# A change to a kernel

A Trainium2 kernel in raw Bass. Each change is traced through the code before it is run; then its result is given, and at the end why.

## The inputs

From the reference program:

~~~python
D_MODEL = 1024
BATCH = 1
SEQ = 1024
DEPTH = 2
GRID_W = 64
CTX_LEN = 256
HEAD_DIM = 64
GROUP_HEADS = 4
GROUP_WIDTH = GROUP_HEADS * HEAD_DIM
N_MIXERS = 4
MIX_WIDTH = N_MIXERS * GROUP_WIDTH
KV_HEADS = 2
KV_GROUPS = GROUP_HEADS // KV_HEADS
KV_WIDTH = KV_HEADS * HEAD_DIM
GDN_CONV = 3
GDN_CHUNK = 64
HGRN_CHUNK = 16
Q_BLOCK = 128
WINDOW = 128
ROPE_THETA = 10000.0
D_FF = 2816
FFN_CONV = 3
N_MOD = 6
EPS = 1e-6
NEG = -1e30
F32 = jnp.float32
IN_SIZES = (
    3 * GROUP_WIDTH,
    GROUP_WIDTH,
    2 * GROUP_HEADS,
    2 * GROUP_HEADS,
    GROUP_WIDTH,
    2 * KV_WIDTH,
    GROUP_WIDTH,
    2 * KV_WIDTH,
    GROUP_WIDTH,
    2 * GROUP_WIDTH,
    GROUP_WIDTH,
    GROUP_WIDTH,
)
IN_WIDTH = sum(IN_SIZES)
kernel_name = 'hybrid_parallel_heads_dit_block'
_drawn_inputs = setup_inputs
def setup_inputs(seed: int = 0) -> dict:
    key = jax.random.key(seed)
    ks = jax.random.split(key, 25)
    def normal(k, shape, scale):
        return jax.random.normal(k, shape, F32) * scale
    def gain(k, shape):
        return 1.0 + 0.05 * jax.random.normal(k, shape, F32)
    dt = jnp.exp(jax.random.uniform(ks[14], (DEPTH, 2, GROUP_HEADS), F32, math.log(1e-3), math.log(1e-1)))
    return {
        'x': normal(ks[0], (BATCH, SEQ, D_MODEL), 1.0),
        'c': normal(ks[1], (BATCH, D_MODEL), 1.0),
        'ctx': normal(ks[2], (BATCH, CTX_LEN, D_MODEL), 1.0),
        'c_ctx': normal(ks[3], (D_MODEL,), 1.0),
        'ada_w': normal(ks[4], (DEPTH, D_MODEL, N_MOD * D_MODEL), D_MODEL ** -0.5),
        'ada_b': normal(ks[5], (DEPTH, N_MOD * D_MODEL), 0.02),
        'norm_pre_mix': gain(ks[6], (DEPTH, D_MODEL)),
        'norm_post_mix': gain(ks[7], (DEPTH, D_MODEL)),
        'norm_pre_ffn': gain(ks[8], (DEPTH, D_MODEL)),
        'norm_post_ffn': gain(ks[9], (DEPTH, D_MODEL)),
        'w_in': normal(ks[10], (DEPTH, D_MODEL, IN_WIDTH), D_MODEL ** -0.5),
        'w_out': normal(ks[11], (DEPTH, MIX_WIDTH, D_MODEL), MIX_WIDTH ** -0.5),
        'gdn_conv_w': normal(ks[12], (DEPTH, GDN_CONV, 3 * GROUP_WIDTH), GDN_CONV ** -0.5),
        'gdn_a_log': jnp.log(jax.random.uniform(ks[13], (DEPTH, 2, GROUP_HEADS), F32, 1.0, 16.0)),
        'gdn_dt_bias': dt + jnp.log(-jnp.expm1(-dt)),
        'gdn_norm': gain(ks[15], (DEPTH, HEAD_DIM)),
        'attn_q_norm': gain(ks[16], (DEPTH, HEAD_DIM)),
        'attn_k_norm': gain(ks[17], (DEPTH, HEAD_DIM)),
        'swa_sink': normal(ks[18], (DEPTH, GROUP_HEADS), 0.5),
        'hgrn_lb_raw': normal(ks[19], (DEPTH, 2, GROUP_WIDTH), 0.5),
        'hgrn_norm': gain(ks[20], (DEPTH, HEAD_DIM)),
        'ffn_w_up': normal(ks[21], (DEPTH, D_MODEL, 2 * D_FF), D_MODEL ** -0.5),
        'ffn_conv_w': normal(ks[22], (DEPTH, FFN_CONV, 2 * D_FF), FFN_CONV ** -0.5),
        'ffn_conv_b': normal(ks[23], (DEPTH, 2 * D_FF), 0.02),
        'ffn_w_down': normal(ks[24], (DEPTH, D_FF, D_MODEL), D_FF ** -0.5),
    }
def setup_inputs(seed=0):
    import zlib
    import numpy as np
    out = dict(_drawn_inputs(seed))
    spreads = {}
    factors = {'gdn_norm': 2.953,
     'attn_q_norm': 8.0,
     'attn_k_norm': 8.0,
     'swa_sink': 59.076,
     'hgrn_lb_raw': 7.213,
     'hgrn_norm': 2.904,
     'ffn_conv_b': 4.096}
    for name, (base, spread) in spreads.items():
        noise = np.random.default_rng([zlib.crc32(name.encode()), seed]).standard_normal(out[name].shape)
        drawn = base * np.exp(spread * noise) if base else spread * noise
        out[name] = jnp.asarray(drawn.astype(out[name].dtype))
    for name, factor in factors.items():
        out[name] = (out[name] * factor).astype(out[name].dtype)
    return out
~~~

## The kernel

This version passes the check below. Parts that the changes do not touch are left out, as marked.

~~~python
from contextlib import ExitStack
import numpy as np
import concourse.bass as bass
from concourse import mybir
ALU = mybir.AluOpType
ACT = mybir.ActivationFunctionType
F32 = mybir.dt.float32
F32R = mybir.dt.float32r
U32 = mybir.dt.uint32
BF16 = mybir.dt.bfloat16
AX_X = mybir.AxisListType.X
P = 128
D_MODEL = 1024
SEQ = 1024
CTX = 256
T = SEQ + CTX
DEPTH = 2
HD = 64
H = 4
# ... lines 20 to 28 left out
T_HF, T_HI, T_BK, T_BV, T_CK, T_CV, T_GK, T_GV, T_GQ, T_Z, T_BQ, T_CQ, T_HQ, T_HG, T_BETA = (
# ... lines 30 to 32 left out
N_IN = 27
# ... lines 34 to 43 left out
V_KNORM = V_QNORM + 1
V_HNORM = V_KNORM + 1
V_ALOG = V_HNORM + 1
# ... lines 47 to 53 stand in the diff
N_BLOCKS = ITEM_START[1] + N_IN * ITEM[1]
# ... lines 55 to 62 stand in the diff
C_PAIR = C_NEG + 2 * HD
PAIRS = 6
C_BAND = C_PAIR + 2 * PAIRS * HD
# ... lines 66 to 72 stand in the diff
    i = np.arange(P)
    c = np.zeros((P, NC), np.float32)
# ... lines 75 to 83 stand in the diff
    c[:, C_CUM:C_CUM + HD] = e <= f
# ... lines 85 to 96 left out
    inv = (1.0 / (np.float32(10000.0) ** (np.arange(n_freq, dtype=np.float32) / np.float32(n_freq)))).astype(np.float32)
    pos = np.arange(SEQ)
    ang = np.concatenate([(pos // 64).astype(np.float32)[:, None] * inv,
# ... lines 100 to 106 stand in the diff
        self.nc = nc
        self.count = 0
        self.marks = []
        self.lent = {}
    def phase(self):
        self.count += 1
        self.lent = {}
        return ExitStack()
    def sb(self, stack, name, shape, dt=F32, side=None):
        return stack.enter_context(self.nc.sbuf_tensor(f"{name}_{self.count}", shape, dt, side=side))
    def twin(self, stack, name, shape):
        whole = self.sb(stack, name, shape)
        offset = self.nc.sbuf_base - 4 * int(np.prod(shape[1:]))
        return whole, self.nc.alloc_sbuf_tensor_at(f"{name}_rest_{self.count}", shape, F32R, offset=offset)
    def banks(self, stack, name, n):
        return stack.enter_context(self.nc.psum_tensor(f"{name}_{self.count}", [P, n * 512], F32))
    def sem(self, stack, name):
        return stack.enter_context(self.nc.semaphore(f"{name}_{self.count}"))
    def sems(self, stack, name, n):
        return [self.sem(stack, f"{name}{i}") for i in range(n)]
    def mark(self, name):
        if name not in self.lent:
            if len(self.lent) == len(self.marks):
                self.marks.append(Mark(self.sem(self.whole, f"mark{len(self.marks)}")))
            self.lent[name] = self.marks[len(self.lent)]
        return self.lent[name]
    def const(self, col, n=P):
        if col < N_BASE:
            return self.consts[:, col:col + n]
        return self.mix[:, col - N_BASE:col - N_BASE + n]
    def vec(self, col, n=1):
        return self.vecs[:, col:col + n]
# ... lines 139 to 142 left out
class Mark:
    def __init__(self, sem):
        self.sem, self.base = sem, 0
    def at(self, n):
        return self.base + n
def load_phase(k, a):
    with k.phase() as st:
        own_a, vecs_dve, diff_act, own_v = (k.sem(st, s) for s in ("own_a", "vecs_dve", "diff_act", "own_v"))
        vecs_in, x_in = k.sem(st, "vecs_in"), k.sem(st, "x_in")
        with k.nc.Block() as block:
            @block.sync
            def _(sp):
                sp.dma_start(k.all_vecs[:, :, :], a["vecs"]).then_inc(vecs_in, 16)
                sp.dma_start(k.consts[:, :], a["consts"][:, 0:N_BASE]).then_inc(x_in, 16)
                sp.dma_start(k.ada_b[:, :], a["ada_b"]).then_inc(x_in, 16)
                sp.dma_start(k.cond[:, :, :], a["cond_cols"]).then_inc(x_in, 16)
                for t in range(2):
                    sp.dma_start(k.xT[:, t, :], a["xT"][:, t, :]).then_inc(k.x_tiles[t].sem, 16)
                sp.wait_ge(x_in, 48)
                sp.sem_inc(x_in, -48)
# ... lines 163 to 227 left out
class Norm:
    def __init__(self, k, st, n, m_shift, m_scale, sq, acc, r, ps, spill=None, ada=None):
        self.k, self.n, self.m_shift, self.m_scale = k, n, m_shift, m_scale
        self.sq, self.acc, self.r, self.ps, self.spill, self.ada = sq, acc, r, ps, spill, ada
# ... lines 232 to 242 left out
    def close(self):
        if self.ada is not None:
            for m in self.ada_in + self.k.x_tiles:
                m.base += 16
            for m in (self.cond_done, self.ada_done, self.rows_done, self.turned):
                m.base += 1
# ... lines 249 to 359 left out
        for lo, w in SEGS:
# ... lines 361 to 381 left out
def split_products(pe, ps, w, rhs, n_k, n, ready=None):
# ... lines 383 to 392 left out
def input_projection_phase(k, a, layer):
    with k.phase() as st:
        w_hi = k.sb(st, "w_hi", [P, 2, KD, P], F32R)
        raw, w_lo = k.twin(st, "w_raw", [P, 2, KD, P])
        assert layer == 0 or k.nc.sbuf_base == k.factor_at
        out = k.sb(st, "rows", [P, 2, T])
        sq, acc = k.sb(st, "sq", [P, 2, T]), k.sb(st, "acc", [P, T])
        ps = [k.banks(st, f"ps{s}", 3) for s in range(2)]
# ... lines 401 to 415 left out
        if layer == 0:
            early = k.h[:, :, :].rearrange("p t n -> p (t n)").rearrange("p (i c) -> p i c", c=2 * D_MODEL)
            late = ada_w[:, :, :, :].rearrange("p s n c -> p s (n c)")
            extra = k.banks(st, "ada_sums", 2)
# ... lines 420 to 424 left out
        def load(sp, s, tile):
            sp.wait_ge(w_free[s], 1)
            sp.sem_inc(w_free[s], -1)
            sp.dma_start(raw[:, s], a["w_in"][layer, tile]).then_inc(w_in[s], 16)
# ... lines 429 to 464 left out
        def multiply(pe, s, n, ready=None):
# ... lines 466 to 518 left out
            def _(pe):
                if layer == 0:
                    norm.tensor(pe)
                multiply(pe, 0, T, (norm.even_pe, norm.odd_pe))
                with pe.Fori(0, whole_pairs) as i:
                    multiply(pe, 1, T)
                    multiply(pe, 0, T)
                with pe.Fori(0, pairs - whole_pairs) as i:
                    multiply(pe, 1, n_own)
                    multiply(pe, 0, n_own)
            @block.gpsimd
            def _(pool):
                norm.gpsimd(pool, lambda: None)
# ... lines 532 to 593 left out
        norm.close()
        centre_done.base += 6
        for m in (tap_done, side_done):
# ... lines 597 to 603 stand in the diff
        r = k.sb(st, "r", [P, 2, T])
        gated = k.sb(st, "gated", [P, 2, T])
        ps = [k.banks(st, f"ps{s}", 3) for s in range(2)]
        z_in, sq_done, sum_done, ln_done, root_done, gain_done, gated_done, closed = (
            k.mark(m) for m in "z_in sq_done sum_done ln_done root_done gain_done gated_done closed".split())
        with k.nc.Block() as block:
            @block.sync
# ... lines 611 to 616 stand in the diff
                for s in range(2):
                    act.activation(sq[:, s, 0:n], o[:, s, 0:n], ACT.Square).then_inc(sq_done.sem, 1)
                act.preload_act_table_set("natural_log_exp_and_others")
                for s in range(2):
                    act.wait_ge(sum_done.sem, sum_done.at(s + 1))
                    act.activation(r[:, s, 0:n], ps[s][:, 0:n], ACT.Ln, scale=1.0 / HD, bias=k.eps[:, 0:1]).then_inc(ln_done.sem, 1)
                    act.wait_ge(ln_done.sem, ln_done.at(s + 1))
                    act.activation(r[:, s, 0:n], r[:, s, 0:n], ACT.Exp, scale=-0.5).then_inc(root_done.sem, 1)
            @block.tensor
            def _(pe):
                for s in range(2):
                    pe.wait_ge(sq_done.sem, sq_done.at(s + 1))
                    for lo, w in SEGS[0:2 if n == SEQ else 3]:
                        mm = pe.matmul(ps[s][:, lo:lo + w], k.const(C_BLK), sq[:, s, lo:lo + w], start=True, stop=True)
                    mm.then_inc(sum_done.sem, 1)
            @block.vector
            def _(dve):
                for s in range(2):
                    dve.tensor_scalar(gated[:, s, 0:n], o[:, s, 0:n], k.vec(gain_col), None, ALU.mult).then_inc(gain_done.sem, 1)
# ... lines 636 to 639 left out
                for s in range(2):
                    dve.wait_ge(gated_done.sem, gated_done.at(s + 1))
                    dve.wait_ge(root_done.sem, root_done.at(s + 1))
                    dve.tensor_tensor(k.oT[:, oT_tile + s, 0:n], gated[:, s, 0:n], r[:, s, 0:n], ALU.mult).then_inc(closed.sem, 1)
# ... lines 644 to 649 left out
def gdn_rows_phase(k, qkv, bg):
    with k.phase() as st:
        sq = k.sb(st, "sq", [P, 4, T])
        ps = [k.banks(st, f"ps{s}", 3) for s in range(2)]
# ... lines 654 to 660 left out
        sq_done, pool_sq, sums_done, ln_done, root_done, unit_done = (
            k.mark(n) for n in "csq_done cpool_sq csums_done cln_done croot_done unit_done".split())
        g = slice(G_ROW, G_ROW + 2 * H)
        with k.nc.Block() as block:
            @block.sync
            def _(sp):
                for j in range(2):
                    sp.dma_start(qkv[:, j, :], k.rows[T_GDN[j]]).then_inc(rows_in[j].sem, 16)
                sp.dma_start(bg[:, :], k.rows[T_BETA][0:HD]).then_inc(gates_in.sem, 16)
                for j in range(2, 4):
                    sp.dma_start(qkv[:, j, :], k.rows[T_GDN[j]]).then_inc(rows_in[j].sem, 16)
                for j in range(4, 6):
                    sp.dma_start(qkv[:, j, :], k.rows[T_GDN[j]]).then_inc(values_in.sem, 16)
                sp.wait_ge(values_in.sem, values_in.at(32))
# ... lines 675 to 697 left out
            def _(pool):
                for j in range(2, 4):
                    pool.wait_ge(rows_in[j].sem, rows_in[j].at(16))
                    pool.tensor_tensor(sq[:, j, :], qkv[:, j, :], qkv[:, j, :], ALU.mult).then_inc(pool_sq.sem, 1)
# ... lines 702 to 745 left out
def gdn_mixer_phase(k, qkv, bg_rows, out, with_ctx):
    with k.phase() as st:
# ... lines 748 to 754 left out
        pair = [k.sb(st, f"pair{d}", [P, 2, 2, 2, HD]) for d in range(2)]
# ... lines 756 to 768 left out
        after = k.sb(st, "after", [P, 2, NT, H])
# ... lines 770 to 780 left out
        both = range(2)
# ... lines 782 to 804 left out
        y_done, vn_done, z_done, o_begun, o_done, state_done = (
# ... lines 806 to 1500 left out
def hgrn_mixer_phase(k, o, with_ctx):
    with k.phase() as st:
# ... lines 1503 to 1505 left out
        raw = k.sb(st, "raw", [P, 2, T])
# ... lines 1507 to 1518 left out
        both = range(2)
# ... lines 1520 to 1524 left out
        raw_in = [k.mark(f"raw_in{s}") for s in both]
        v_in, q_in = ([k.mark(f"{m}{a}") for a in range(2)] for m in ("v_in", "q_in"))
        sig_done, rows_done, clear_done, masks_done, zero_done = (
# ... lines 1528 to 1576 left out
        lv_merged, seen = {}, {True: 0, False: 0}
# ... lines 1578 to 1587 left out
        with k.nc.Block() as block:
            @block.sync
            def _(sp):
                for a in range(2):
                    for d in range(2):
                        if a:
                            sp.wait_ge(sig_done.sem, sig_done.at(d + 1))
                        sp.dma_start(raw[:, d, :], k.rows[T_HF + 2 * d + a]).then_inc(raw_in[d].sem, 16)
                    sp.dma_start(q[:, a, :], k.rows[T_HQ + a]).then_inc(q_in[a].sem, 16)
                    sp.dma_start(v[:, a, :], k.rows[T_HI + a]).then_inc(v_in[a].sem, 16)
                for a in range(2):
                    sp.wait_ge(v_in[a].sem, v_in[a].at(16))
# ... lines 1600 to 1663 left out
            def _(dve):
                def rows(a):
# ... lines 1666 to 1804 left out
            def _(pe):
# ... lines 1806 to 1841 left out
                def values(a):
                    pe.wait_ge(v_in[a].sem, v_in[a].at(16))
                    turns(3 * a, lambda c: v[:, a, c * P:(c + 1) * P])
# ... lines 1845 to 1917 left out
        for m, count in ((sig_done, 4), (rows_done, 4), (clear_done, 1), (masks_done, 1), (zero_done, 1),
                         (diag_in, 4), (started, 2), (queries_scaled, 24), (diag_done, 2 * len(widths)), (diag_read, 2 * len(widths)),
                         (step_done, 24), (lv_done, 24), (dve_merged, 20), (act_merged, 4), (turn_done, 18),
                         (turn_taken, 18), (add_done, 8), (tots_done, 12), (chunk_part, 4), (gathered, 24), (out_done, 4), (out_added, 4)):
# ... lines 1922 to 1979 stand in the diff
                    square(1)
                    factor(0)
# ... lines 1982 to 2047 stand in the diff
                def sums(j):
                    pe.wait_ge(sq_done.sem, sq_done.at(j + 1))
                    if j == 2:
                        pe.wait_ge(ln_done.sem, ln_done.at(1))
                    for lo, w in SEGS:
# ... lines 2053 to 2089 stand in the diff
        self.g, self.heads, self.first, self.width = g, heads, first, width
        self.units, self.maxima = units, maxima
def query_blocks(window, with_ctx):
    near_ctx = SEQ // P
# ... lines 2094 to 2117 left out
    if with_ctx:
        for g in range(2):
            units = [[(near_ctx + j, 2 * g + x, SEQ, CTX, CTX * x, CTX * x, ()) for x in range(2)] for j in range(2)]
# ... lines 2121 to 2127 stand in the diff
        negm = k.sb(st, "negm", [P, 3, 4])
        share = k.sb(st, "share", [HD, 2, 512])
        sinks = k.sb(st, "sinks", [P, 3, 512])
        scores = k.banks(st, "scores", 3)
# ... lines 2132 to 2154 left out
        def rows_after(n, i):
            if n + 1 >= count:
                return False
            if window:
# ... lines 2159 to 2164 stand in the diff
                    h, q, keys, bands, lo, hi = blocks[n].maxima[p]
# ... lines 2166 to 2205 left out
                def values(n, i):
# ... lines 2207 to 2236 left out
            def _(act):
# ... lines 2238 to 2245 left out
                def rows(n):
# ... lines 2247 to 2252 left out
                    if window:
                        if n >= 3:
                            act.wait_ge(den_done.sem, den_done.at(n - 2))
                        for e, h in enumerate(b.heads):
                            at = slice(e * b.width, (e + 1) * b.width)
                            ins = act.activation(sinks[HD:P, n % 3, at], mrow[o:o + HD, at], ACT.Exp,
                                                 scale=scale, bias=k.vecs[o:o + HD, V_SINK + h:V_SINK + h + 1])
                        ins.then_inc(sink_done.sem, 1)
# ... lines 2261 to 2267 stand in the diff
                for n in range(count):
# ... lines 2269 to 2277 left out
            def _(dve):
# ... lines 2279 to 2295 left out
                def rows(n):
# ... lines 2297 to 2302 left out
                    dve.tensor_tensor(place, mrow[o + 32:o + HD, 0:512].rearrange("p (a f) -> p a f", f=b.width),
                                      place.bitcast(F32), ALU.subtract).then_inc(mlo_done.sem, 1)
                def output(n):
                    b = blocks[n]
                    dve.wait_ge(pv_done.sem, pv_done.at(first_unit[n + 1]))
                    if window:
                        dve.wait_ge(sink_done.sem, sink_done.at(n + 1))
                        dve.tensor_tensor(share[:, n % 2, :], outs[n % 2][HD:P, 0:512], sinks[HD:P, n % 3, :],
                                          ALU.add).then_inc(den_done.sem, 1)
# ... lines 2312 to 2340 left out
        for m in (s1_done, max_done):
            m.base += 4 * count
        for m in (s2_done, prob_done, pv_done):
            m.base += first_unit[count]
        if window:
# ... lines 2346 to 2370 stand in the diff
        self.m_gate, self.m_shift, self.m_scale = m_gate, m_shift, m_scale
        self.y, self.sq1, self.sq2, self.acc1, self.acc2, self.r1, self.r2, self.sums = (
            y, sq1, sq2, acc1, acc2, r1, r2, sums)
        for m in self.names:
            k.mark(m)
    names = ("sq1_done acc1_done sum1_done ln1_done r1_done scaled x_added sq2_done acc2_done sum2_done ln2_done r2_done "
             "h_done hi_done lo_done").split()
    def mark(self, name):
        return self.k.mark(name)
# ... lines 2380 to 2383 left out
        lo, w = self.segs[s]
        return slice(lo, lo + w)
    def square1(self, act, s, p, src):
# ... lines 2387 to 2396 left out
        act.activation(into, src, ACT.Square).then_inc(sq1_done.sem, 1)
    def add1(self, dve, s, p):
# ... lines 2399 to 2401 left out
        if p:
# ... lines 2403 to 2405 left out
            dve.tensor_tensor(acc, acc, self.sq1[:, p % 2, 0:w], ALU.add).then_inc(acc1_done.sem, 1)
# ... lines 2407 to 2472 left out
        at = 256 * (s % 2)
# ... lines 2474 to 2501 left out
    def upper(self, act, s, t):
        h_done, hi_done = self.mark("h_done"), self.mark("hi_done")
# ... lines 2504 to 2506 left out
    def lower(self, dve, s, t):
        hi_done, lo_done = self.mark("hi_done"), self.mark("lo_done")
# ... lines 2509 to 2512 left out
    def close(self):
        n = len(self.segs)
        for name in self.names:
            per = {"acc1_done": 7, "acc2_done": 7, "sum1_done": 1, "ln1_done": 1, "r1_done": 1, "sum2_done": 1,
                   "ln2_done": 1, "r2_done": 1}.get(name, 8)
            self.k.mark(name).base += per * n
def segment_products(pe, place, w, rhs, cols, n_k, wait=None):
# ... lines 2520 to 2526 left out
def mix_out_ffn_phase(k, a, layer, n):
    with k.phase() as st:
# ... lines 2529 to 2531 left out
        tiles = range(KD)
# ... lines 2533 to 2543 left out
        ps = [k.banks(st, f"ps{s}", 3) for s in range(2)]
        spare = k.banks(st, "spare", 2)
        sums = [spare[:, 0:512], spare[:, 512:1024]]
        def over(name, shape, offset, dt=F32):
# ... lines 2548 to 2622 left out
        def sync_group(sp, j, first=False, last=False):
# ... lines 2624 to 2751 left out
        def vector_down(dve, first=False, last_group=False):
            def add(o, src, lo, hi):
# ... lines 2754 to 3124 left out
def build(nc, a):
    k = Chip(nc)
    with ExitStack() as st:
        k.whole = st
        k.rows = nc.dram_tensor("rows", (N_IN, P, T), F32).ap()
        k.x_dram = nc.dram_tensor("x_spilled", (P, KD, T), F32).ap()
        k.consts = k.sb(st, "consts", [P, N_BASE])
        k.all_vecs = k.sb(st, "vecs", [P, DEPTH, NV])
        k.ada_b = k.sb(st, "ada_b", [P, N_BLOCKS])
        k.all_mods = k.sb(st, "mods", [P, N_BLOCKS, 2])
# ... lines 3135 to 3140 stand in the diff
        k.all_sink = k.sb(st, "sink", [P, DEPTH, H])
# ... lines 3142 to 3144 left out
        for layer in range(DEPTH):
            with_ctx = layer < DEPTH - 1
            n = T if with_ctx else SEQ
            k.vecs, k.lb, k.expa, k.sink = (t[:, layer, :] for t in (k.all_vecs, k.all_lb, k.all_expa, k.all_sink))
            k.mods = k.all_mods[:, layer * N_MOD * KD:(layer + 1) * N_MOD * KD, :]
# ... lines 3150 to 3161 stand in the diff
                    k.count += 1
                    k.hi = k.sb(inner, "h_hi", [P, KD, T], F32R)
                    mix_out_ffn_phase(k, a, layer, n)
def layouts(x, c, ctx, c_ctx, ada_w, ada_b, norm_pre_mix, norm_post_mix, norm_pre_ffn, norm_post_ffn,
# ... lines 3166 to 3169 left out
    def tiles(w, n_k):
# ... lines 3171 to 3184 left out
    for l in range(DEPTH):
        w = w_in[l]
        qkv_z, beta, a, rest = w[:, :1024], w[:, 1024:1032], w[:, 1032:1040], w[:, 1040:].copy()
        for at in (0, 512):
# ... lines 3189 to 3195 left out
        for col, vec in ((V_PRE_MIX, norm_pre_mix), (V_POST_MIX, norm_post_mix), (V_PRE_FFN, norm_pre_ffn),
                         (V_POST_FFN, norm_post_ffn)):
            v[:, col:col + KD] = cols(vec[l])
        v[:, V_GCONV:V_GCONV + 18] = cols(gdn_conv_w[l])
        v[:, V_FCONV:V_FCONV + 6 * KF] = cols(ffn_conv_w[l])
        v[:, V_FBIAS:V_FBIAS + 2 * KF] = cols(ffn_conv_b[l])
# ... lines 3202 to 3207 stand in the diff
        v[:, V_SINK:V_SINK + H] = np.asarray(swa_sink[l])[None, :]
        vecs.append(v)
    out["w_in"], out["vecs"] = np.stack(ins), np.stack(vecs, 1)
# ... lines 3211 to 3227 left out
~~~

## The check

Each version is built for the chip and then run in the instruction-level simulator with its race detector on. The run must end, and the outputs must be finite and agree with the reference within bounds. A version can fail by a data race, a semaphore race, a deadlock, NaN or inf, wrong values, a read of memory that it has not written, or a refusal by the build. The simulator fills memory that was never written with NaN and refuses most reads of bytes that still belong to an earlier tile. The race detector takes semaphore waits and drains, with what follows from them, as order. Queue order serves between TensorE's matmuls and transposes, except in the row-tile case below; on another engine it does not order a compute instruction's write after an earlier compute instruction's read, whatever the distance. It also counts as data races, when nothing orders them, two engines on one PSUM bank and 32-partition quadrant, reads included; two matmuls from different row tiles of one tiling mode into one bank and quadrant; and two Pool instructions in which different Q7 cores both read or both write the same 16 partitions, the cores being counted from each operand's start partition. A wait on an engine's compute instruction covers its earlier compute instructions. Most reads of SBUF or PSUM bytes last written under another tensor's name are refused, padding included.

## Change 1, to the kernel above

~~~diff
--- before.py
+++ after.py
@@ -47,7 +47,9 @@
 V_DTB = V_ALOG + 1
 V_LB = V_DTB + 1
 V_SINK = V_LB + DEPTH * 4
-NV = V_SINK + H
+V_QSWAP = V_SINK + H
+V_KSWAP = V_QSWAP + 1
+NV = V_KSWAP + 1
 N_FIRST = 2 * KD
 ITEM = (2, 1)
 ITEM_START = (N_FIRST, N_FIRST + N_IN * ITEM[0])
@@ -55,8 +57,7 @@
 C_IDENT = 0
 C_ONES = C_IDENT + P
 C_BLK = C_ONES + P
-C_ROT = C_BLK + P
-C_EYE = C_ROT + P
+C_EYE = C_BLK + P
 C_CUM = C_EYE + HD
 C_STR = C_CUM + 2 * HD
 C_NEG = C_STR + 2 * HD
@@ -66,7 +67,7 @@
 C_COS = C_BAND + 3 * P
 C_SIN = C_COS + SEQ
 NC = C_SIN + SEQ
-N_BASE = C_ROT
+N_BASE = C_EYE
 N_MIX = C_BAND
 SEGS = ((0, 512), (512, 512), (1024, 256))
 def constants():
@@ -75,9 +76,6 @@
     c[:, C_IDENT:C_IDENT + P] = np.eye(P)
     c[:, C_ONES:C_ONES + P] = 1
     c[:, C_BLK:C_BLK + P] = (i[:, None] // HD) == (i[None, :] // HD)
-    for m in range(0, P, 2):
-        c[m + 1, C_ROT + m] = -1
-        c[m, C_ROT + m + 1] = 1
     a, b = i[:, None], i[None, :]
     e, f = i[:, None] % HD, np.arange(HD)[None, :]
     c[:, C_EYE:C_EYE + HD] = e == f
@@ -100,7 +98,7 @@
                           (pos % 64).astype(np.float32)[:, None] * inv], axis=-1)
     pair = (i % HD) // 2
     c[:, C_COS:C_COS + SEQ] = np.cos(ang.astype(np.float64))[:, pair].T
-    c[:, C_SIN:C_SIN + SEQ] = np.sin(ang.astype(np.float64))[:, pair].T
+    c[:, C_SIN:C_SIN + SEQ] = np.sin(ang.astype(np.float64))[:, pair].T * np.where(i % 2, 1, -1)[:, None]
     return c
 class Chip:
     def __init__(self, nc):
@@ -597,7 +595,7 @@
             m.base += sum(len(conv_parts(rows_of(t))) for t in range(T_GK, T_GQ + 2))
 def conv_parts(n):
     return [(0, SEQ)] + ([(SEQ, n)] if n > SEQ else [])
-def gate_phase(k, o, oT_tile, z_tile, gain_col, n):
+def gate_phase(k, o, oT_tile, z_tile, gain_col, n, ahead=None):
     with k.phase() as st:
         z = k.sb(st, "z", [P, 2, T])
         sq = k.sb(st, "sq", [P, 2, T])
@@ -611,6 +609,8 @@
             def _(sp):
                 for s in range(2):
                     sp.dma_start(z[:, s, 0:n], k.rows[z_tile + s][:, 0:n]).then_inc(z_in.sem, 16)
+                if ahead is not None:
+                    ahead(sp)
                 sp.wait_ge(z_in.sem, z_in.at(32))
             @block.scalar
             def _(act):
@@ -1922,58 +1922,79 @@
             m.base += count
         for m in state_done:
             m.base += 38
-def hgrn_group(k, with_ctx):
+def hgrn_group(k, with_ctx, ahead):
     with k.phase() as st:
         o = k.sb(st, "mixed_h", [P, 1, 2, T])
         hgrn_mixer_phase(k, o[:, 0], with_ctx)
-        gate_phase(k, o[:, 0], 6, T_HG, V_HNORM, T if with_ctx else SEQ)
-def attention_rows_phase(k, tiles, normed, table, QA, QB, KA, KB, VO):
+        gate_phase(k, o[:, 0], 6, T_HG, V_HNORM, T if with_ctx else SEQ, ahead)
+class RowsAhead:
+    def __init__(self, k, tiles, x, swapped, v):
+        self.k, self.tiles, self.x, self.swapped, self.v = k, tiles, x, swapped, v
+    def load(self, eng):
+        k = self.k
+        for j in range(3):
+            rows = k.rows[self.tiles[j]]
+            eng.dma_start(self.x[j], rows).then_inc(k.x_ahead[j].sem, 16)
+            for e in range(2):
+                eng.dma_start(self.swapped[j][e:P:2, 0:SEQ], rows[1 - e:P:2, 0:SEQ]).then_inc(k.swapped_ahead[j].sem, 16)
+    def load_values(self, eng):
+        eng.dma_start(self.v, self.k.rows[self.tiles[3]]).then_inc(self.k.v_ahead.sem, 16)
+    def close(self):
+        k = self.k
+        k.v_ahead.base += 16
+        for j in range(3):
+            k.x_ahead[j].base += 16
+            k.swapped_ahead[j].base += 32
+def attention_rows_phase(k, rows, normed, extra, QA, QB, KA, KB, VO):
     with k.phase() as st:
-        rot = k.sb(st, "rot", [P, 2, SEQ])
+        squares = k.sb(st, "squares", [P, 3, T]) if normed else None
         ps = [k.banks(st, f"ps{s}", 3) for s in range(2)]
-        ps_rot = k.banks(st, "ps_rot", 2)
-        raw = [k.oT[:, i, :] for i in (0, 1, 4, 5)]
-        squares = k.sb(st, "squares", [P, 2, T])
-        sq = [squares[:, i, :] for i in range(2)]
-        r = [k.oT[:, 2, :], k.oT[:, 3, :], squares[:, 1, :]]
-        raw_in = [k.mark(f"raw_in{j}") for j in range(4)]
-        sq_done, sums_done, ln_done, root_done, y_done = (
-            k.mark(n) for n in ("sq_done", "sums_done", "ln_done", "root_done", "y_done"))
-        rot_done, rot_taken, cos_done, roped, vt_done, vo_done = (
-            k.mark(n) for n in ("rot_done", "rot_taken", "cos_done", "roped", "vt_done", "vo_done"))
-        hi_done, lo_dve, lo_pool, dup_in, zero_done = (
-            k.mark(n) for n in ("hi_done", "lo_dve", "lo_pool", "dup_in", "zero_done"))
-        cos, sin = table[:, 3 * P:3 * P + SEQ], table[:, 3 * P + SEQ:]
+        x, swapped, v = rows.x, rows.swapped, rows.v
+        sq = [squares[:, j, :] for j in range(2)] if normed else None
+        r = [extra[:, 1, :], extra[:, 2, :], squares[:, 2, :]] if normed else None
+        sq_done, sums_done, ln_done, root_done, sin_done, cos_done, context_done, added, roped = (
+            k.mark(n) for n in "sq_done sums_done ln_done root_done sin_done cos_done context_done added roped".split())
+        vt_done, vo_done, hi_done, lo_dve, lo_pool, dup_in, zero_done = (
+            k.mark(n) for n in "vt_done vo_done hi_done lo_dve lo_pool dup_in zero_done".split())
+        cos, sin = k.table[:, 3 * P:3 * P + SEQ], k.table[:, 3 * P + SEQ:]
         own_rows = [slice(HD * g, HD * (g + 1)) for g in range(2)]
         far_rows = [slice(HD * (1 - g), HD * (2 - g)) for g in range(2)]
         gains = (V_KNORM, V_QNORM, V_QNORM)
+        swapped_gains = (V_KSWAP, V_QSWAP, V_QSWAP)
+        ready = roped if normed else added
         with k.nc.Block() as block:
             @block.sync
             def _(sp):
-                for j in range(4):
-                    sp.dma_start(raw[j], k.rows[tiles[j]]).then_inc(raw_in[j].sem, 16)
+                if normed:
+                    rows.load_values(sp)
                 for g in range(2):
                     sp.wait_ge(hi_done.sem, hi_done.at(1 + g))
                     sp.dma_start(KB[own_rows[g], g, :].bitcast(F32), KA[own_rows[g], g, :].bitcast(F32)).then_inc(dup_in.sem, 16)
-                for x in range(2):
+                for e in range(2):
                     for g in range(2):
-                        sp.wait_ge(hi_done.sem, hi_done.at(3 + 2 * x + g))
-                        sp.dma_start(QA[far_rows[g], 2 * g + x, :].bitcast(F32),
-                                     QA[own_rows[g], 2 * g + x, :].bitcast(F32)).then_inc(dup_in.sem, 16)
+                        sp.wait_ge(hi_done.sem, hi_done.at(3 + 2 * e + g))
+                        sp.dma_start(QA[far_rows[g], 2 * g + e, :].bitcast(F32),
+                                     QA[own_rows[g], 2 * g + e, :].bitcast(F32)).then_inc(dup_in.sem, 16)
                 sp.wait_ge(dup_in.sem, dup_in.at(6 * 16))
             @block.scalar
             def _(act):
                 def square(j):
-                    act.wait_ge(raw_in[j].sem, raw_in[j].at(16))
+                    act.wait_ge(k.x_ahead[j].sem, k.x_ahead[j].at(16))
                     if j == 2:
                         act.wait_ge(sums_done.sem, sums_done.at(1))
-                    act.activation(sq[j % 2], raw[j], ACT.Square).then_inc(sq_done.sem, 1)
+                    act.activation(sq[j % 2], x[j], ACT.Square).then_inc(sq_done.sem, 1)
                 def factor(j):
-                    act.wait_ge(sums_done.sem, sums_done.at(min(j + 2, 3) if j == 2 else j + 1))
+                    act.wait_ge(sums_done.sem, sums_done.at(j + 1))
                     act.activation(r[j], ps[j % 2][:, 0:T], ACT.Ln, scale=1.0 / HD, bias=k.eps[:, 0:1])\
                         .then_inc(ln_done.sem, 1)
                     act.wait_ge(ln_done.sem, ln_done.at(j + 1))
                     act.activation(r[j], r[j], ACT.Exp, scale=-0.5).then_inc(root_done.sem, 1)
+                def values():
+                    act.wait_ge(vt_done.sem, vt_done.at(1))
+                    for g in range(2):
+                        act.activation(VO[:, g, :, 0:HD],
+                                       ps[1][:, 0:T].rearrange("p (c f) -> p c f", f=P)[:, :, HD * g:HD * (g + 1)],
+                                       ACT.Copy).then_inc(vo_done.sem, 1)
                 if normed:
                     act.preload_act_table_set("natural_log_exp_and_others")
                     square(0)
@@ -1982,66 +2003,104 @@
                     square(2)
                     factor(1)
                     factor(2)
-                act.wait_ge(vt_done.sem, vt_done.at(1))
+                else:
+                    values()
+                act.wait_ge(ready.sem, ready.at(1))
                 for g in range(2):
-                    act.activation(VO[:, g, :, 0:HD],
-                                   ps[1][:, 0:T].rearrange("p (c f) -> p c f", f=P)[:, :, HD * g:HD * (g + 1)],
-                                   ACT.Copy).then_inc(vo_done.sem, 1)
-                act.wait_ge(roped.sem, roped.at(1))
-                for g in range(2):
-                    act.activation(KA[own_rows[g], g, :], raw[0][own_rows[g], :], ACT.Copy).then_inc(hi_done.sem, 1)
-                for x in range(2):
-                    act.wait_ge(roped.sem, roped.at(2 + x))
+                    act.activation(KA[own_rows[g], g, :], x[0][own_rows[g], :], ACT.Copy).then_inc(hi_done.sem, 1)
+                for e in range(2):
+                    act.wait_ge(ready.sem, ready.at(2 + e))
                     for g in range(2):
-                        act.activation(QA[own_rows[g], 2 * g + x, :], raw[1 + x][own_rows[g], :], ACT.Copy)\
+                        act.activation(QA[own_rows[g], 2 * g + e, :], x[1 + e][own_rows[g], :], ACT.Copy)\
                             .then_inc(hi_done.sem, 1)
+                if normed:
+                    values()
             @block.vector
             def _(dve):
-                def rope(j):
+                def partner(j):
+                    dve.wait_ge(k.table_ahead.sem, k.table_ahead.at(16))
+                    dve.wait_ge(k.swapped_ahead[j].sem, k.swapped_ahead[j].at(32))
                     if normed:
-                        dve.wait_ge(root_done.sem, root_done.at(j + 1))
-                        dve.scalar_tensor_tensor(raw[j], raw[j], k.vec(gains[j]), r[j], ALU.mult, ALU.mult)\
-                            .then_inc(y_done.sem, 1)
-                    dve.wait_ge(rot_done.sem, rot_done.at(j + 1))
-                    dve.tensor_tensor(rot[:, j % 2, :], ps_rot[:, 0:SEQ], sin, ALU.mult).then_inc(rot_taken.sem, 1)
-                    dve.wait_ge(rot_taken.sem, rot_taken.at(j + 1))
+                        dve.scalar_tensor_tensor(swapped[j][:, 0:SEQ], swapped[j][:, 0:SEQ], k.vec(swapped_gains[j]), sin,
+                                                 ALU.mult, ALU.mult).then_inc(sin_done.sem, 1)
+                    else:
+                        dve.tensor_tensor(swapped[j][:, 0:SEQ], swapped[j][:, 0:SEQ], sin, ALU.mult).then_inc(sin_done.sem, 1)
+                def itself(j):
+                    dve.wait_ge(sq_done.sem, sq_done.at(j + 1))
+                    dve.scalar_tensor_tensor(x[j][:, 0:SEQ], x[j][:, 0:SEQ], k.vec(gains[j]), cos, ALU.mult, ALU.mult)\
+                        .then_inc(cos_done.sem, 1)
+                    dve.tensor_scalar(x[j][:, SEQ:T], x[j][:, SEQ:T], k.vec(gains[j]), None, ALU.mult).then_inc(context_done.sem, 1)
+                def together(j):
+                    dve.wait_ge(sin_done.sem, sin_done.at(j + 1))
                     dve.wait_ge(cos_done.sem, cos_done.at(j + 1))
-                    dve.tensor_tensor(raw[j][:, 0:SEQ], raw[j][:, 0:SEQ], rot[:, j % 2, :], ALU.add)\
-                        .then_inc(roped.sem, 1)
-                rope(0)
-                rope(1)
-                dve.wait_ge(hi_done.sem, hi_done.at(2))
-                for g in range(2):
-                    dve.tensor_tensor(KA[far_rows[g], g, :], raw[0][own_rows[g], :],
-                                      KA[own_rows[g], g, :].bitcast(F32), ALU.subtract).then_inc(lo_dve.sem, 1)
-                rope(2)
-                for x in range(2):
-                    dve.wait_ge(hi_done.sem, hi_done.at(3 + 2 * x))
-                    dve.tensor_tensor(QB[own_rows[0], x, :], raw[1 + x][own_rows[0], :],
-                                      QA[own_rows[0], x, :].bitcast(F32), ALU.subtract).then_inc(lo_dve.sem, 1)
+                    dve.tensor_tensor(x[j][:, 0:SEQ], x[j][:, 0:SEQ], swapped[j][:, 0:SEQ], ALU.add).then_inc(added.sem, 1)
+                def over_norm(j):
+                    dve.wait_ge(added.sem, added.at(j + 1))
+                    dve.wait_ge(context_done.sem, context_done.at(j + 1))
+                    dve.wait_ge(root_done.sem, root_done.at(j + 1))
+                    dve.tensor_tensor(x[j], x[j], r[j], ALU.mult).then_inc(roped.sem, 1)
+                def rest_of_keys():
+                    for g in range(2):
+                        dve.wait_ge(hi_done.sem, hi_done.at(g + 1))
+                        dve.tensor_tensor(KA[far_rows[g], g, :], x[0][own_rows[g], :],
+                                          KA[own_rows[g], g, :].bitcast(F32), ALU.subtract).then_inc(lo_dve.sem, 1)
+                def rest_of_queries(e):
+                    dve.wait_ge(hi_done.sem, hi_done.at(3 + 2 * e))
+                    dve.tensor_tensor(QB[own_rows[0], e, :], x[1 + e][own_rows[0], :],
+                                      QA[own_rows[0], e, :].bitcast(F32), ALU.subtract).then_inc(lo_dve.sem, 1)
+                if normed:
+                    partner(0)
+                    itself(0)
+                    partner(1)
+                    itself(1)
+                    together(0)
+                    together(1)
+                    partner(2)
+                    over_norm(0)
+                    itself(2)
+                    over_norm(1)
+                    together(2)
+                    rest_of_keys()
+                    over_norm(2)
+                else:
+                    for j in range(3):
+                        partner(j)
+                    for j in range(3):
+                        together(j)
+                    rest_of_keys()
+                rest_of_queries(0)
+                rest_of_queries(1)
                 dve.wait_ge(lo_dve.sem, lo_dve.at(4))
             @block.gpsimd
             def _(pool):
-                pool.memset(VO[:, :, :, HD:P], 1.0).then_inc(zero_done.sem, 1)
-                for g in range(2):
-                    one = HD * (1 - g)
-                    pool.wait_ge(zero_done.sem, zero_done.at(4 * g + 1))
-                    pool.memset(QB[far_rows[g], 2 * g:2 * g + 2, :].bitcast(F32), 0.0)
-                    pool.memset(KB[far_rows[g], g, :].bitcast(F32), 0.0).then_inc(zero_done.sem, 1)
-                    pool.wait_ge(zero_done.sem, zero_done.at(4 * g + 2))
-                    pool.memset(KB[one:one + 1, g, :].bitcast(F32), 1.0).then_inc(zero_done.sem, 1)
-                    pool.wait_ge(zero_done.sem, zero_done.at(4 * g + 3))
-                    pool.memset(KB[one + 32:one + 33, g, :].bitcast(F32), 1.0).then_inc(zero_done.sem, 1)
-                    pool.wait_ge(zero_done.sem, zero_done.at(4 * g + 4))
-                    pool.sem_inc(zero_done.sem, 1)
-                for j in range(3):
-                    pool.wait_ge(rot_done.sem, rot_done.at(j + 1))
-                    pool.tensor_tensor(raw[j][:, 0:SEQ], raw[j][:, 0:SEQ], cos, ALU.mult).then_inc(cos_done.sem, 1)
-                pool.wait_ge(cos_done.sem, cos_done.at(3))
-                for x in range(2):
-                    pool.wait_ge(hi_done.sem, hi_done.at(4 + 2 * x))
-                    pool.tensor_tensor(QB[own_rows[1], 2 + x, :], raw[1 + x][own_rows[1], :],
-                                       QA[own_rows[1], 2 + x, :].bitcast(F32), ALU.subtract).then_inc(lo_pool.sem, 1)
+                def zero_queries(g):
+                    return pool.memset(QB[far_rows[g], 2 * g:2 * g + 2, :].bitcast(F32), 0.0)
+                if normed:
+                    pool.memset(VO[:, :, :, HD:P], 1.0).then_inc(zero_done.sem, 1)
+                    for g in range(2):
+                        one = HD * (1 - g)
+                        pool.wait_ge(zero_done.sem, zero_done.at(4 * g + 1))
+                        zero_queries(g).then_inc(zero_done.sem, 1)
+                        pool.wait_ge(zero_done.sem, zero_done.at(4 * g + 2))
+                        pool.memset(KB[far_rows[g], g, :].bitcast(F32), 0.0).then_inc(zero_done.sem, 1)
+                        pool.wait_ge(zero_done.sem, zero_done.at(4 * g + 3))
+                        pool.memset(KB[one:one + 1, g, :].bitcast(F32), 1.0).then_inc(zero_done.sem, 1)
+                        pool.wait_ge(zero_done.sem, zero_done.at(4 * g + 4))
+                        pool.memset(KB[one + 32:one + 33, g, :].bitcast(F32), 1.0).then_inc(zero_done.sem, 1)
+                    pool.wait_ge(zero_done.sem, zero_done.at(9))
+                else:
+                    pool.wait_ge(k.table_ahead.sem, k.table_ahead.at(16))
+                    for j in range(3):
+                        pool.wait_ge(k.x_ahead[j].sem, k.x_ahead[j].at(16))
+                        pool.tensor_tensor(x[j][:, 0:SEQ], x[j][:, 0:SEQ], cos, ALU.mult).then_inc(cos_done.sem, 1)
+                    pool.wait_ge(cos_done.sem, cos_done.at(3))
+                    for g in range(2):
+                        zero_queries(g).then_inc(zero_done.sem, 1)
+                        pool.wait_ge(zero_done.sem, zero_done.at(g + 1))
+                for e in range(2):
+                    pool.wait_ge(hi_done.sem, hi_done.at(4 + 2 * e))
+                    pool.tensor_tensor(QB[own_rows[1], 2 + e, :], x[1 + e][own_rows[1], :],
+                                       QA[own_rows[1], 2 + e, :].bitcast(F32), ALU.subtract).then_inc(lo_pool.sem, 1)
                 pool.wait_ge(lo_pool.sem, lo_pool.at(2))
             @block.tensor
             def _(pe):
@@ -2053,37 +2112,21 @@
                         mm = pe.matmul(ps[j % 2][:, lo:lo + w], k.const(C_BLK), sq[j % 2][:, lo:lo + w],
                                        start=True, stop=True)
                     mm.then_inc(sums_done.sem, 1)
-                def turn(j):
-                    if normed:
-                        pe.wait_ge(y_done.sem, y_done.at(j + 1))
-                    else:
-                        pe.wait_ge(raw_in[j].sem, raw_in[j].at(16))
-                    if j:
-                        pe.wait_ge(rot_taken.sem, rot_taken.at(j))
-                    for lo, w in SEGS[:2]:
-                        mm = pe.matmul(ps_rot[:, lo:lo + w], k.const(C_ROT), raw[j][:, lo:lo + w],
-                                       start=True, stop=True)
-                    mm.then_inc(rot_done.sem, 1)
                 if normed:
                     sums(0)
                     sums(1)
                     sums(2)
-                turn(0)
-                pe.wait_ge(raw_in[3].sem, raw_in[3].at(16))
-                if normed:
                     pe.wait_ge(ln_done.sem, ln_done.at(2))
+                pe.wait_ge(k.v_ahead.sem, k.v_ahead.at(16))
                 for c in range(NT):
-                    mm = pe.transpose(ps[1][:, c * P:(c + 1) * P], raw[3][:, c * P:(c + 1) * P], k.const(C_IDENT))
+                    mm = pe.transpose(ps[1][:, c * P:(c + 1) * P], v[:, c * P:(c + 1) * P], k.const(C_IDENT))
                 mm.then_inc(vt_done.sem, 1)
-                turn(1)
-                turn(2)
-        for m in raw_in:
-            m.base += 16
+        rows.close()
         if normed:
-            for m in (sq_done, sums_done, ln_done, root_done, y_done):
+            for m in (sq_done, sums_done, ln_done, root_done, context_done, roped):
                 m.base += 3
-        for m, n in ((rot_done, 3), (rot_taken, 3), (cos_done, 3), (roped, 3), (vt_done, 1), (vo_done, 2),
-                     (hi_done, 6), (lo_dve, 4), (lo_pool, 2), (dup_in, 96), (zero_done, 9)):
+        for m, n in ((sin_done, 3), (cos_done, 3), (added, 3), (vt_done, 1), (vo_done, 2), (hi_done, 6), (lo_dve, 4),
+                     (lo_pool, 2), (dup_in, 96), (zero_done, 9 if normed else 2)):
             m.base += n
 class Queries:
     def __init__(self, g, heads, first, width, units, maxima):
@@ -2121,7 +2164,7 @@
             maxima = [(2 * g + x, SEQ + P * i, [(SEQ, CTX, 256)], (), 256, 512) for x in range(2) for i in range(2)]
             blocks.append(Queries(g, [2 * g, 2 * g + 1], SEQ, CTX, units, maxima))
     return blocks
-def attention_phase(k, QA, QB, KA, KB, VO, oT_tile, window, table, with_ctx):
+def attention_phase(k, QA, QB, KA, KB, VO, oT_tile, window, with_ctx, ahead=None):
     with k.phase() as st:
         masks = k.sb(st, "masks", [P, 3, P], F32R)
         prob = k.sb(st, "prob", [P, 3, 512])
@@ -2159,6 +2202,11 @@
                 return i == min(1, len(blocks[n].units) - 2)
             return i == (7 if n < 7 else 4 if n == 7 else 0)
         with k.nc.Block() as block:
+            @block.sync
+            def _(sp):
+                if ahead is not None:
+                    ahead.load(sp)
+                    ahead.load_values(sp)
             @block.tensor
             def _(pe):
                 def maximum(n, p):
@@ -2261,7 +2309,7 @@
                 act.preload_act_table_set("natural_log_exp_and_others")
                 act.activation(masks[:, 0, :], k.const(C_IDENT), ACT.Copy)
                 act.activation(masks[:, 1:3, :],
-                               table[:, 0:3 * P].rearrange("p (m f) -> p m f", f=P)[:, 0:3:2, :], ACT.Copy)\
+                               k.table[:, 0:3 * P].rearrange("p (m f) -> p m f", f=P)[:, 0:3:2, :], ACT.Copy)\
                     .then_inc(masks_in.sem, 1)
                 rows(0)
                 exponential(0, 0)
@@ -2346,25 +2394,27 @@
             for m in (sink_done, den_done):
                 m.base += count
         masks_in.base += 1
-def table_phase(k, a, table):
-    with k.phase() as st:
-        came = k.sem(st, "came")
-        with k.nc.Block() as block:
-            @block.sync
-            def _(sp):
-                sp.dma_start(table[:, :], a["consts"][:, N_MIX:NC]).then_inc(came, 16)
-                sp.wait_ge(came, 16)
-                sp.sem_inc(came, -16)
+def full_rows(k, v):
+    return RowsAhead(k, (T_BK, T_BQ, T_BQ + 1, T_BV), [k.oT[:, t, :] for t in (0, 1, 4)], [k.oT[:, t, :] for t in (2, 3, 5)], v)
+def load_attention_ahead(k, a, sp):
+    full_rows(k, None).load(sp)
+    sp.dma_start(k.table[:, :], a["consts"][:, N_MIX:NC]).then_inc(k.table_ahead.sem, 16)
 def attention_groups(k, a, with_ctx):
     with k.phase() as st:
-        table = k.sb(st, "trig", [P, NC - N_MIX])
         QA, QB = (k.sb(st, n, [P, H, T], F32R) for n in ("QA", "QB"))
         KA, KB = (k.sb(st, n, [P, 2, T], F32R) for n in ("KA", "KB"))
         VO = k.sb(st, "VO", [P, 2, NT, P])
-        table_phase(k, a, table)
-        for window, tq, tk, tv, out in ((False, T_BQ, T_BK, T_BV, 2), (True, T_CQ, T_CK, T_CV, 4)):
-            attention_rows_phase(k, (tk, tq, tq + 1, tv), not window, table, QA, QB, KA, KB, VO)
-            attention_phase(k, QA, QB, KA, KB, VO, out, window, table, with_ctx)
+        assert k.nc.sbuf_base == k.table_at
+        k.sb(st, "trig_place", [P, NC - N_MIX])
+        extra = k.sb(st, "extra", [P, 3, T])
+        full = full_rows(k, extra[:, 0, :])
+        window = RowsAhead(k, (T_CK, T_CQ, T_CQ + 1, T_CV), [k.oT[:, t, :] for t in (0, 1, 4)],
+                           [k.oT[:, 5, :], extra[:, 0, :], extra[:, 1, :]], extra[:, 2, :])
+        attention_rows_phase(k, full, True, extra, QA, QB, KA, KB, VO)
+        attention_phase(k, QA, QB, KA, KB, VO, 2, False, with_ctx, window)
+        attention_rows_phase(k, window, False, extra, QA, QB, KA, KB, VO)
+        attention_phase(k, QA, QB, KA, KB, VO, 4, True, with_ctx)
+        k.table_ahead.base += 16
 class Refresh:
     def __init__(self, k, segs, orders, m_gate, m_shift, m_scale, y, sq1, sq2, acc1, acc2, r1, r2, sums):
         self.k, self.segs, self.orders = k, segs, orders
@@ -3135,6 +3185,8 @@
         k.eps = k.sb(st, "eps", [P, 1])
         k.dots = k.sb(st, "dots", [P, 2, 2])
         k.cond = k.sb(st, "cond_cols", [P, KD, 2])
+        k.x_ahead, k.swapped_ahead = ([Mark(k.sem(st, f"{m}{j}")) for j in range(3)] for m in ("x_ahead", "swapped_ahead"))
+        k.v_ahead, k.table_ahead = Mark(k.sem(st, "v_ahead")), Mark(k.sem(st, "table_ahead"))
         k.x_tiles = [Mark(k.sem(st, f"x_tile{t}")) for t in range(KD)]
         k.all_lb = k.sb(st, "lb", [P, DEPTH, 8])
         k.all_expa = k.sb(st, "expa", [P, DEPTH, 1])
@@ -3150,12 +3202,15 @@
             with ExitStack() as trunk:
                 k.count += 1
                 k.oT, k.o_lo = k.h, k.lo = k.twin(trunk, "h_whole", [P, KD, T])
+                if layer == 0:
+                    k.table_at = k.nc.sbuf_base + 4 * T * (2 * H + 6)
+                    k.table = k.nc.alloc_sbuf_tensor_at("trig", [P, NC - N_MIX], F32, offset=k.table_at)
                 with ExitStack() as mixers:
                     k.mix = k.sb(mixers, "mix", [P, max(N_MIX - N_BASE, 2 * D_MODEL)], side="right")
                     with ExitStack() as inner:
                         k.hi = k.sb(inner, "h_hi", [P, KD, T], F32R)
                         input_projection_phase(k, a, layer)
-                    hgrn_group(k, with_ctx)
+                    hgrn_group(k, with_ctx, lambda sp: load_attention_ahead(k, a, sp))
                     attention_groups(k, a, with_ctx)
                     gdn_group(k, with_ctx)
                 with ExitStack() as inner:
@@ -3202,6 +3257,8 @@
         for col, vec in ((V_GNORM, gdn_norm), (V_QNORM, attn_q_norm), (V_KNORM, attn_k_norm), (V_HNORM, hgrn_norm)):
             v[:HD, col] = vec[l]
             v[HD:, col] = vec[l]
+        swap = np.arange(P) % HD ^ 1
+        v[:, V_QSWAP], v[:, V_KSWAP] = np.asarray(attn_q_norm[l])[swap], np.asarray(attn_k_norm[l])[swap]
         v[G_ROW:G_ROW + 8, V_ALOG] = np.asarray(gdn_a_log[l]).reshape(-1)
         v[G_ROW:G_ROW + 8, V_DTB] = np.asarray(gdn_dt_bias[l]).reshape(-1)
         v[:, V_LB:V_LB + 8] = cols(hgrn_lb_raw)
~~~

### Trace

1. Hunks in diff order.
 - Column indices: `V_QSWAP` and `V_KSWAP` are added, so NV grows by 2.
 - `C_ROT` goes, `N_BASE = C_EYE`, and the sine rows gain a sign.
 - `gate_phase` takes `ahead`, a call on SP.
 - `RowsAhead` is new: x, swapped and value DMAs on their own semaphores.
 - `attention_rows_phase` is rewritten: no rotation matmul and no `ps_rot` banks, DVE and Pool orders changed, and memsets cut when not `normed`.
 - `attention_phase` gains a sync block that loads the window rows.
 - `table_phase` goes; `k.table` lies at a fixed address `table_at`.
 - `build` adds 8 semaphores and `trig`. `layouts` fills the swapped gains.

2. Constants. `C_EYE = C_BLK + P` = 384, and the old `C_ROT` was also 384, so `N_BASE` stays 384. The mix part is 64+128+128+128+768 = 1216 columns, under the 2048 of `2 * D_MODEL`. The table is `3*P + 2*SEQ` = 2432 columns, 9728 bytes, and `cos` at `3 * P` still fits. No printed line still uses `C_ROT`.

3. Is the rotation the same? The old matrix gave out[m] = -y[m+1] on even m and out[m+1] = y[m]. `swapped[j][e:P:2, 0:SEQ]` takes `rows[1 - e:P:2, 0:SEQ]`: e=0 puts odd rows on even partitions and e=1 the reverse, 64 each. The sine is -1 times on even and +1 times on odd rows, and `pair` is equal within a pair. The gain on the swapped row must be the partner's: `np.arange(P) % HD ^ 1` parses as `(i % HD) ^ 1`, which is that index. The factor r is equal over a head's 64 rows, so applying it after the sum is the same algebra. Context columns get gain, then r.

4. Is the partition step of 2 legal? The Trainium skill's one-row rule on dim 0 is for compute engines; these are DMAs, whose partition comes from dim 0 (DMA page), and the step is in dim 0. Later dims stay within the row. No DVE operand has this step.

5. Where is the table? `table_at = sbuf_base + 4 * T * (2 * H + 6)` is 14 rows of 5120, or 71680 bytes past the trunk. QA and QB take 4T floats each, KA and KB 2T each, VO 2*10*128 = 2T: 14T. The assert holds if the base stands where it stood in `build`; mix is on the right side, and the inner stacks have closed. Could `alloc_sbuf_tensor_at` move the base? `twin` uses it for an overlay, and `k.factor_at` is an address compared with the base later, so fixed-place tensors already exist there.

6. Does the table DMA hit live bytes in the HGRN gate? Live there are `mixed_h` 2T and z, sq, r, gated 2T each: 10T, which ends before 14T. The HGRN mixer's tensors ended with their block. `trig_place` is never written, so the last writer before every read is `trig`. GDN may overwrite it, but layer 1 reloads it.

7. Do the ahead rows hit live bytes? In the gate, DMAs write oT tiles 0,1,4 and 2,3,5; the gate writes tiles 6 and 7. During full attention they write oT 0,1,4,5 and extra 0,1,2, while the output goes to tiles 2 and 3. Extra held V, r[0] and r[1] of the rows phase, whose block has closed. Window attention writes tiles 4 and 5, after the rows phase consumed them. Whether attention's left-out lines use oT as scratch is not shown.

8. Semaphores of the prefetch. Full: x +16 each, swapped two DMAs +32, waited at 32, the complete total, which the DMA page requires. V is loaded by `rows.load_values(sp)` and waited by PE at 16. Window: the same by `ahead`. `rows.close()` adds 16, 32 and 16 once per use; `table_ahead.base += 16` comes once per layer. The window DMAs start after the full phase's waits, in a later block. Unfinished DMAs crossing a block are not new: `load_phase` leaves `x_tiles` unwaited.

9. Normed ACT and PE by hand. square 0 and 1 fill squares 0 and 1; `square(2)` reuses squares 0 after sums_done 1. `sums(2)` rewrites ps[0] after ln_done 1; factor 1 reads ps[1], other banks. The transposes into ps[1] wait for ln_done 2. Factor 2 uses sums_done 3 and writes squares 2, which nobody else uses.

10. Normed DVE. `itself(j)` overwrites x[j] after sq_done j+1, so ACT's read is finished, and x's arrival follows through ACT's wait. `together` waits sin_done and cos_done; `over_norm` waits added, context_done and root_done. Is there a cycle? `itself(2)` needs square 2, which needs sums_done 1 only. `rest_of_keys` needs hi_done 2, which needs roped 1, already issued. ACT then waits for roped 2, then for roped 3, which `over_norm(2)` gives after hi_done 2. The chain runs; `values()` comes last and blocks nobody.

11. Window path. Pool waits the table and each x, multiplies by cos, and increments cos_done 1..3. DVE forms the sine products and then waits cos_done j+1. ACT does `values()` first; PE needs only v_ahead. The context columns are read by ACT after `added`, itself after Pool's x wait. `added` supplies ready 1..3. Nothing waits back on ACT.

12. Dropped memsets. In the window, VO columns HD:P and the KB far rows with their ones are kept from the full phase. The window phase writes VO 0:HD and the KB own rows, all else standing. QB far rows, where `rows` places the maxima, are zeroed again. A left-out writer of KB or VO cannot be excluded, though none is printed.

13. Pool core overlaps. Normed zero_done runs 1, then 2..5 and 6..9, each memset preceded by a wait on the last; the final wait is 9. Window: the three cos products share a start partition, then wait 3; memsets at 64 and 0 have waits 1 and 2 after them. The rest products at 64 follow. Bases 9 and 2 agree.

14. Base updates: sin, cos, added 3 each in both paths; context and roped only when normed. hi_done 6, lo_dve 4, lo_pool 2, dup_in 96, vo_done 2: all match.

15. Space. The rows phase holds 71680 + 9728 + 15360 + 15360 = 112128 bytes, plus trunk 40960, `xT` 40960 and mix 8192: 202240, with small permanent tensors, under about 208 KiB. The attention phase has `extra` in place of `squares`, and its printed buffers come to some 18 KiB. PSUM falls from 8 banks to 6.

16. Weighing: no printed line gives a fault. The riskiest access is the table and rows written during the HGRN gate; the 10T against 14T sum, the tile split and the waits on `table_ahead`, `x_ahead` and `swapped_ahead` close it. What is left is the unseen part of attention and the address assert. The forecast is a pass.

Verdict before the run: it passes the check (chance of passing: 82 in 100).

### Result

The version passed the check.

## Why change 1 passed

A near version failed with a data race:

~~~text
RaceCondition: Serialization hazard (Pool instruction with Q7 core 4 writing SBUF partitions 64-79 then Pool instruction with Q7 core 0 writing SBUF partitions 64-79): the earlier instruction is Pool instruction #82 and engine Pool is only synchronized with Pool instructions through #81 when the current instruction issues; two Q7 cores both reading, or both writing, the same 16 SBUF partitions at the same time can corrupt data and hang the Pool engine (seen on trn2 hardware). Make the Pool engine wait for the earlier instruction's completion before it issues the current one.
Earlier instruction:
[cut]
~~~

From that version to this one:

~~~diff
--- before.py
+++ after.py
@@ -2080,11 +2080,13 @@
                     for g in range(2):
                         one = HD * (1 - g)
+                        pool.wait_ge(zero_done.sem, zero_done.at(4 * g + 1))
                         zero_queries(g).then_inc(zero_done.sem, 1)
+                        pool.wait_ge(zero_done.sem, zero_done.at(4 * g + 2))
                         pool.memset(KB[far_rows[g], g, :].bitcast(F32), 0.0).then_inc(zero_done.sem, 1)
-                        pool.wait_ge(zero_done.sem, zero_done.at(5 * g + 3))
+                        pool.wait_ge(zero_done.sem, zero_done.at(4 * g + 3))
                         pool.memset(KB[one:one + 1, g, :].bitcast(F32), 1.0).then_inc(zero_done.sem, 1)
+                        pool.wait_ge(zero_done.sem, zero_done.at(4 * g + 4))
                         pool.memset(KB[one + 32:one + 33, g, :].bitcast(F32), 1.0).then_inc(zero_done.sem, 1)
-                        pool.wait_ge(zero_done.sem, zero_done.at(5 * g + 5))
-                        pool.sem_inc(zero_done.sem, 1)
+                    pool.wait_ge(zero_done.sem, zero_done.at(9))
                 else:
                     pool.wait_ge(k.table_ahead.sem, k.table_ahead.at(16))
@@ -2092,7 +2094,8 @@
                         pool.wait_ge(k.x_ahead[j].sem, k.x_ahead[j].at(16))
                         pool.tensor_tensor(x[j][:, 0:SEQ], x[j][:, 0:SEQ], cos, ALU.mult).then_inc(cos_done.sem, 1)
+                    pool.wait_ge(cos_done.sem, cos_done.at(3))
                     for g in range(2):
                         zero_queries(g).then_inc(zero_done.sem, 1)
-                    pool.wait_ge(zero_done.sem, zero_done.at(2))
+                        pool.wait_ge(zero_done.sem, zero_done.at(g + 1))
                 for e in range(2):
                     pool.wait_ge(hi_done.sem, hi_done.at(4 + 2 * e))
@@ -2124,5 +2127,5 @@
                 m.base += 3
         for m, n in ((sin_done, 3), (cos_done, 3), (added, 3), (vt_done, 1), (vo_done, 2), (hi_done, 6), (lo_dve, 4),
-                     (lo_pool, 2), (dup_in, 96), (zero_done, 11 if normed else 2)):
+                     (lo_pool, 2), (dup_in, 96), (zero_done, 9 if normed else 2)):
             m.base += n
 class Queries:
~~~

The likeliest place to break was Pool's order on partitions 64 to 127. `VO[:, :, :, HD:P]` starts at partition 0, so its core 4 writes 64-79. `zero_queries(0)` starts at `far_rows[0]`, partition 64, so its core 0 writes 64-79 too. The message states the rule: two Q7 cores writing the same 16 partitions need a completion wait between them. The GPSIMD page agrees that consecutive Pool instructions are no barrier between cores.

Here `pool.wait_ge(zero_done.sem, zero_done.at(4 * g + 1))` stands before `zero_queries(g)`. At g = 0 it asks for 1, which the `VO` memset gives. The near version has no wait there. Its message, core 4 then core 0 on 64-79 and Pool synchronized only through #81 while #82 is the earlier instruction, fits this pair. It is the likely pair, as the full rows phase runs first.

The window path has the same shape: a cos product from partition 0, then `QB` at 64. `pool.wait_ge(cos_done.sem, cos_done.at(3))`, added between the two versions, closes it. Whether that gap alone fails is not run.

The earlier kernel had the `4 * g + 1` wait before the same `QB` memset.

On a chip. No chip run of this version is shown, and a pass in the simulator leaves that open.

The trace in hindsight. The forecast was right. Step 13 decided it: zero_done goes 1, then 2..5 and 6..9, with a wait before each memset after the first, and cos_done 3 precedes the window memsets. It held the real risk, though step 16 named the gate's prefetch as riskiest.

Step 9, "which nobody else uses": `over_norm(2)` on DVE reads squares 2 as r[2], after root_done 3. Step 10, "needs sums_done 1 only": `square(2)` also waits x_ahead[2] at 16 and is queued behind `factor(0)`. Step 11, "Nothing waits back on ACT": DVE, Pool and SP wait on hi_done, which ACT gives; no cycle follows. Step 15, "`extra` in place of `squares`": `extra` is already in the rows sum; attention just lacks `squares`.

Steps 5, 7 and 12 leaned on unseen lines: the base assert, oT scratch, KB and VO writers. The pass settles these for the simulator.

To carry over. When Pool memsets or products are reordered or their waits thinned, count the Q7 cores from each operand's start partition. Between a write from partition 0 and a following write from partition 64 that overlap, look for a wait on the first one's completion.
